# A change to a kernel

A Trainium2 kernel in Tile. Each change is traced through the code before it is run; then its result is given, and at the end why.

## The inputs

From the reference program:

~~~python
D_MODEL = 1024
BATCH = 1
SEQ = 1024
DEPTH = 1
CTX_LEN = 256
GRID_W = 64
MIX_WIDTH = D_MODEL
LRU_WIDTH = MIX_WIDTH // 2
LRU_BLOCK = 64
LRU_HEADS = LRU_WIDTH // LRU_BLOCK
LRU_C = 8.0
SSD_INNER = MIX_WIDTH - LRU_WIDTH
SSD_HEAD_DIM = 64
SSD_HEADS = SSD_INNER // SSD_HEAD_DIM
SSD_GROUPS = 2
SSD_HPG = SSD_HEADS // SSD_GROUPS
SSD_STATE = 128
SSD_CHUNK = 128
SSD_XBC = SSD_INNER + 2 * SSD_GROUPS * SSD_STATE
SSD_DT = 2 * SSD_HEADS
CONV_K = 4
CONV_LEFT = 1
D_FF = 4 * D_MODEL
N_SCAN_COLS = LRU_WIDTH + SSD_XBC + SSD_DT
N_IN_COLS = N_SCAN_COLS + LRU_WIDTH + SSD_INNER
N_MOD = 6
EPS = 1e-6
kernel_name = 'hybrid_rglru_ssd_prefix_dit_block'
~~~

The reference program's inputs, by name, type and shape:

~~~text
x: float32 [1, 1024, 1024]
c: float32 [1, 1024]
ctx: float32 [1, 256, 1024]
c_ctx: float32 [1024]
ada_w: float32 [1, 1024, 6144]
ada_b: float32 [1, 6144]
norm1_g: float32 [1, 1024]
norm2_g: float32 [1, 1024]
w_in: float32 [1, 1024, 2576]
lru_conv_w: float32 [1, 4, 512]
lru_conv_b: float32 [1, 512]
lru_wa: float32 [1, 2, 8, 64, 64]
lru_ba: float32 [1, 2, 512]
lru_wx: float32 [1, 2, 8, 64, 64]
lru_bx: float32 [1, 2, 512]
lru_lambda: float32 [1, 2, 512]
ssd_conv_w: float32 [1, 4, 1024]
ssd_conv_b: float32 [1, 1024]
ssd_dt_bias: float32 [1, 2, 8]
ssd_a_log: float32 [1, 2, 8]
ssd_d: float32 [1, 8]
ssd_norm_g: float32 [1, 512]
w_out: float32 [1, 1024, 1024]
mlp_w1: float32 [1, 1024, 4096]
mlp_w2: float32 [1, 4096, 1024]
final_g: float32 [1024]
~~~

## The kernel

This version passes the check below. Parts that the changes do not touch are left out, as marked.

~~~python
from contextlib import ExitStack
import concourse.bass as bass
import concourse.tile as tile
from concourse import mybir
from concourse._compat import with_exitstack
F32 = mybir.dt.float32
F32R = mybir.dt.float32r
BF16 = mybir.dt.bfloat16
AF = mybir.ActivationFunctionType
ALU = mybir.AluOpType
PSUM = bass.MemoryType.PSUM
DRAM = bass.MemoryType.DRAM
P = 128
D = 1024
NK = 8
NT = 8
NCH = 10
L = 1024
LC = 256
LT = L + LC
BLK = 1286
EPS = 1e-6
EARLY = 400
EARLY_W = 400
ORDER = (
# ... lines 26 to 28 left out
NB = 11
ADA_N = 4
M_E = 15
TICK_K, TICK_5 = range(8), range(8)
M_S = 9
ADA_S = 2
CH_GELU = True
CH_SILU = True
CH_EXP = False
ST_STEP = 14
F32_K = (range(8), range(8), (), ())
RAW2 = (2, 3)
ADA_FIRST = False
EARLY_M = 100
SF_STEP = 16
G_XP = 1
NW = 5
NX_LATE = False
N2_MOD = 9
G2_S = 5
EARLY_C, XP_N = 150, 3
EARLY_G = 0
GW_N = 2
MT_N, WA_N, W1_N, HB_N, SP_N = 8, 2, 7, 10, 5
W2_N, HR_N, EARLY_A, EARLY_B, EARLY_E = 5, 4, 40, 200, 60
X_MID = tuple((f, i) for f in (7, 4) for i in range(4))
X_END = ((7, 0), (7, 1), (4, 0), (7, 2), (4, 1), (7, 3), (4, 2), (4, 3))
G_N = 2
CONV = ((1, 0), (1, 1))
PIECES = ((0, 512), (512, 1024), (1024, 1280))
V_C, V_ADAB, V_N1, V_N2 = 0, 16, 64, 72
V_LCW, V_LCB, V_BA, V_BX, V_LAM = 80, 96, 100, 108, 116
V_SCW, V_SCB, V_NG, V_N = 124, 156, 164, 168
R_DTB, R_ALOG, R_D, R_N = 0, 16, 32, 40
# ... lines 63 to 82 left out
):
    nc = tc.nc
    vec, act, pool, pe = nc.vector, nc.scalar, nc.gpsimd, nc.tensor
    cst = ctx.enter_context(tc.tile_pool(name="cst", bufs=1))
    dram = ctx.enter_context(tc.tile_pool(name="dram", bufs=1, space=DRAM))
    psm = ctx.enter_context(tc.tile_pool(name="psm", bufs=3, space=PSUM))
    psa = ctx.enter_context(tc.tile_pool(name="psa", bufs=2, space=PSUM))
    pst = ctx.enter_context(tc.tile_pool(name="pst", bufs=2, space=PSUM))
    psp = ctx.enter_context(tc.tile_pool(name="psp", bufs=1, space=PSUM))
    def mm_ps(name):
        return psm.tile([P, 512], F32, tag="mm", name=name)
    def a_ps(name):
        return psa.tile([P, 512], F32, tag="a", name=name)
    def t_ps(name):
        return pst.tile([P, 512], F32, tag="t", name=name)
    z_dram = dram.tile([NT, P, 512], F32, name="z_dram")
    y_dram = dram.tile([4, P, L], F32, name="y_dram")
    lg_dram = dram.tile([4, P, L], F32, name="lg_dram")
    g1_dram = dram.tile([1, D], F32, name="g1_dram")
    g2_dram = dram.tile([1, D], F32, name="g2_dram")
    m_dram = dram.tile([NT, P, 2, 512], F32, name="m_dram")
    x1_dram = dram.tile([NT, P, D], F32, name="x1_dram")
    hs_dram = dram.tile([4, 7, P, 4, 512], F32, name="hs_dram")
    fmv = cst.tile([P, V_N], F32, name="fmv")
    nc.sync.dma_start(fmv, fmv_in)
    c5 = cst.tile([P, 3, P], F32, name="c5")
    nc.sync.dma_start(c5, cst_in[:, 0:3, :])
    rowv = cst.tile([P, R_N], F32, name="rowv")
    ident, tri_le, tri_ge = c5[:, 0, :], c5[:, 1, :], c5[:, 2, :]
    sel = cst.tile([P, 2], F32, name="sel")
    vec.tensor_tensor(sel[:4, :], ident[:4, 0:2], ident[:4, 2:4], ALU.add)
    eps = cst.tile([P, 1], F32, name="eps")
    vec.memset(eps, EPS)
    ones = cst.tile([P, P], F32, name="ones")
    vec.memset(ones, 1.0)
    gt_r = cst.tile([P, P], F32R, name="gt_r")
    lt_r = cst.tile([P, P], F32R, name="lt_r")
    last_tab = [None]
    def tab(out_, in_, func, chain=True, **kw):
        ins = act.activation(out_, in_, func, **kw).ins
        if not chain:
            return
        if last_tab[0] is not None:
            tc.add_manual_dep(
                ins,
                last_tab[0].name,
                mybir.DependencyInfo(mybir.DependencyClass.NoSync, mybir.DependencyReason.DATA),
                reason="activation table order",
            )
        last_tab[0] = ins
    def split(hi, lo, src):
        act.copy(hi, src)
        vec.tensor_sub(lo, src, hi.bitcast(F32))
    def softplus(out_, v, n, tmp):
        w, s, q = (tmp[:, j * n : (j + 1) * n] for j in range(3))
        act.activation(w, v, AF.Abs)
        tab(w, w, AF.Exp, scale=-1.0)
        vec.tensor_scalar(s, w, 2.0, None, ALU.add)
        vec.reciprocal(s, s)
        vec.tensor_tensor(s, s, w, ALU.mult)
        vec.tensor_tensor(w, s, s, ALU.mult)
# ... lines 144 to 149 left out
    with ExitStack() as mctx:
        wctx, hctx, cctx, sctx = ExitStack(), ExitStack(), ExitStack(), ExitStack()
        actx, xctx, qctx = ExitStack(), ExitStack(), ExitStack()
        wp = wctx.enter_context(tc.tile_pool(name="wp", bufs=NW, side="right", reuse_waits="tile"))
        wq = qctx.enter_context(tc.tile_pool(name="wq", bufs=1, side="right", reuse_waits="tile"))
        hp = hctx.enter_context(tc.tile_pool(name="hp", bufs=NB, reuse_waits="tile"))
        ap_x = xctx.enter_context(tc.tile_pool(name="ap_x", bufs=1, reuse_waits="tile"))
        def blk(name, dt=F32):
            return hp.tile([P, BLK], dt, tag="b", name=name)
        def up(name, dt=F32, n=512):
            return wq.tile([P, 512], dt, tag="up", name=name, bufs=4)[:, :n]
        def load_split(src, n, name, scale=None, row=None, nk=8):
            res = []
            per = 528 // n
            for q in range(nk // per):
                raw = wp.tile([P, 528], F32, tag="raw", name=f"{name}r{q}", bufs=2)[:, : per * n]
                hi = wp.tile([P, 528], F32R, tag="whi", name=f"{name}h{q}")[:, : per * n]
                lo = wp.tile([P, 528], F32R, tag="wlo", name=f"{name}l{q}")[:, : per * n]
                nc.sync.dma_start(raw, src[:, per * q * n : per * (q + 1) * n])
                if row is not None:
                    for k in range(per):
                        rk = raw[:, k * n : (k + 1) * n]
                        vec.scalar_tensor_tensor(
                            rk, rk, row[:, per * q + k : per * q + k + 1], scale, ALU.mult, ALU.mult
                        )
                elif scale is not None:
                    rv = raw.rearrange("p (k m) -> p k m", k=per)
                    vec.tensor_tensor(rv, rv, scale.unsqueeze(1).to_broadcast([P, per, n]), ALU.mult)
                split(hi, lo, raw)
                for t in range(per):
                    res.append((hi[:, t * n : (t + 1) * n], lo[:, t * n : (t + 1) * n]))
            return res
        sil = cst.tile([P, 16], F32, name="sil")
        tab(sil, fmv[:, V_C : V_C + 16], AF.Silu)
        silr = cst.tile([P, 8, 4], F32R, name="silr")
        silf = cst.tile([P, 8, 4], F32, name="silf")
# ... lines 186 to 191 left out
        def load_x(i):
            t = blk(f"xt{i}")
            src = x[i * P : (i + 1) * P, :] if i < NT else cx[(i - NT) * P : (i - NT + 1) * P, :]
            nc.sync.dma_start(t[:, :D], src)
            xt[i] = t
        ss = cst.tile([P, NCH], F32, name="ss")
        rs = cst.tile([P, NCH], F32, name="rs")
        groups = ((0, 4), (4, 8), (8, 10))
        def norm_x(g):
            lo_i, hi_i = groups[g]
            for i in range(lo_i, hi_i):
                junk = wq.tile([P, 1024], BF16, tag="gw", name=f"sq{i}", bufs=GW_N)
                act.activation(junk, xt[i][:, :D], AF.Square, accum_out=ss[:, i : i + 1])
            tab(rs[:, lo_i:hi_i], ss[:, lo_i:hi_i], AF.Sqrt, bias=eps, scale=1.0 / D)
            vec.reciprocal(rs[:, lo_i:hi_i], rs[:, lo_i:hi_i])
            for i in range(lo_i, hi_i):
                vec.tensor_scalar(xt[i][:, :D], xt[i][:, :D], rs[:, i : i + 1], None, ALU.mult)
        ap_ = actx.enter_context(tc.tile_pool(name="ap", bufs=1, side="right", reuse_waits="tile"))
        def g1_tile(name, dt=F32R):
            return ap_.tile([P, 512], dt, tag="g1", name=name, bufs=16)
        def g2_tile(name, dt=F32R):
            return ap_x.tile([P, 512], dt, tag="g2", name=name, bufs=NK)
# ... lines 214 to 218 left out
        def fetch(step):
            if step >= len(wl_order):
                return
            with tc.high_priority(offset=EARLY_W):
                fetch_now(step)
        def fetch_now(step):
            kind, j = wl_order[step]
            if kind == "zd":
                wts[step] = load_split(w_zd[j], 264, f"wz{j}")
            else:
                wts[step] = load_split(w_fm[fm_index[(kind, j)]], 128, f"w{kind}{j}")
        mod1 = cst.tile([P, 4, 4, 2], F32, name="mod1")
        gsc = cst.tile([P, 4, 2, 2], F32, name="gsc")
        ada_raw = {}
        def ada1_load(b):
            for k in range(NK):
                raw = ada_raw[b, k] = (g2_tile if b in RAW2 else g1_tile)(f"ada1r{b}{k}", F32)
                nc.sync.dma_start(raw, ada_w1[b, k])
        def ada1(b):
# ... lines 238 to 254 left out
            with tc.high_priority(offset=EARLY_M):
                rows = up(f"rows{b}")
                act.copy(rows[:4, :], ps[:4, :])
                ptm = psp.tile([P, 512], F32, tag="p", name=f"ptm{b}")
# ... lines 259 to 277 left out
        ag[0].extend(tuple(ap_.tile([P, 512], F32R, name=f"a{w}0{k}") for w in "hl") for k in range(NK))
        def tok(k, i):
            g, o = (i // 4, i % 4) if i < NT else (2, i - NT)
            return tuple(t[:, o * P : (o + 1) * P] for t in ag[g][k])
        def modulate(hi, lo, src, tmp, scale, bias, k):
            if k % 2:
                act.activation(tmp, src, AF.Identity, bias=bias, scale=scale)
                act.copy(hi, tmp)
            else:
                act.activation(hi, src, AF.Identity, bias=bias, scale=scale)
                vec.tensor_scalar(tmp, src, scale, bias, ALU.mult, ALU.add)
            vec.tensor_sub(lo, tmp, hi.bitcast(F32))
        def norm1_k(g, k):
            lo_i, hi_i = groups[g]
            n = (hi_i - lo_i) * P
            v = 1 if g == 2 else 0
            pt = t_ps(f"pt{g}{k}")
            for i in range(lo_i, hi_i):
                pe.transpose(pt[:, (i - lo_i) * P : (i - lo_i + 1) * P], xt[i][:, k * P : (k + 1) * P], ident)
            tmp = up(f"mt{g}{k}", n=n)
            b, j = k // 2, k % 2
            modulate(*ag[g][k], pt[:, :n], tmp, gsc[:, b, j, v : v + 1], mod1[:, b, j, v : v + 1], k)
# ... lines 300 to 312 left out
        tick, after = [None], [None]
# ... lines 314 to 347 left out
        def in_piece(wt, pi, name):
            a, b = PIECES[pi]
            n = b - a
            ps = mm_ps(f"{name}p{pi}")
            return in_part(ps, wt, pi, n, range(NK)), a, n, ps
        def order(ins, first):
            tc.add_manual_dep(
                ins,
                first.name,
                mybir.DependencyInfo(mybir.DependencyClass.NoSync, mybir.DependencyReason.DATA),
                reason="issue order",
            )
        def pad_tile(name, first, ctx_too=True):
            t = hp.tile([P, BLK], F32, tag="xp", name=name, bufs=XP_N)
            keep = tc.cur_priority
            if conv_prio[0] is not None:
                tc.cur_priority = conv_prio[0] + 1
            ms = pool.memset(t[:, 0:1], 0.0).ins
            order(ms, first)
            if last_conv[0] is not None:
                order(ms, last_conv[0])
            pool.memset(t[:, 1025:1027], 0.0)
            pool.memset(t[:, 1283:1285] if ctx_too else t[:, 1027:1285], 0.0)
            tc.cur_priority = max(keep, tc.cur_priority)
            return t
        NU = 1282
        last_conv, conv_prio = [None], [None]
        def conv(u, src, w, b):
            conv_prio[0] = tc.cur_priority
            with tc.high_priority(offset=EARLY_C):
                last_conv[0] = act.activation(u[:, :NU], src[:, 0:NU], AF.Identity, bias=b, scale=w[:, 0:1]).ins
                for k in range(1, 4):
                    vec.scalar_tensor_tensor(
                        u[:, :NU], src[:, k : k + NU], w[:, k : k + 1], u[:, :NU], ALU.mult, ALU.add
                    )
        negcl = cst.tile([P, 8], F32, name="negcl")
        halfcl = cst.tile([P, 8], F32, name="halfcl")
        nlam = cst.tile([P, 8], F32, name="nlam")
        def lru_params():
            vec.tensor_scalar(nlam, fmv[:, V_LAM : V_LAM + 8], -1.0, None, ALU.mult)
            softplus(negcl, nlam, 8, up("spl"))
            vec.tensor_scalar(halfcl, negcl, 4.0, None, ALU.mult)
            vec.tensor_scalar(negcl, negcl, -8.0, None, ALU.mult)
        def fm_in(name, wt, perm=False, ctx_too=True, mid=None, pre=None):
            box = {}
            def evac(pi, a, n, ps):
                t = box["t"]
                if pi == 2:
                    act.copy(t[:, 1027:1283], ps[:, :n])
                elif perm:
                    dst = t[:, 1:1025].rearrange("p (r c) -> p c r", c=64)
                    act.copy(dst[:, 32 * pi : 32 * pi + 32, :], ps.rearrange("p (c r) -> p c r", r=16))
                else:
                    act.copy(t[:, 1 + a : 1 + a + n], ps[:, :n])
# ... lines 402 to 410 left out
        def lru(f, lxp):
            u = blk(f"u{f}")
            conv(u, lxp, fmv[:, V_LCW + 4 * f : V_LCW + 4 * f + 4], fmv[:, V_LCB + f : V_LCB + f + 1])
            gh = wq.tile([P, 512], F32R, tag="gw", name=f"gh{f}", bufs=GW_N)
            gl = wq.tile([P, 512], F32R, tag="gw", name=f"gl{f}", bufs=GW_N)
            graw = wp.tile([P, 528], F32, tag="raw", name=f"graw{f}", bufs=2)[:, :512]
# ... lines 417 to 421 left out
            for a, b, o in ((0, 512, 0), (512, 1024, 512), (1026, 1282, 1024)):
# ... lines 423 to 425 left out
                for d in range(2):
                    col = 2 * f + d
                    for g, gt in ((0, rr[d]), (1, ii[d])):
                        wsl = slice((2 * d + g) * P, (2 * d + g + 1) * P)
                        bias = fmv[:, (V_BA, V_BX)[g] + col : (V_BA, V_BX)[g] + col + 1]
                        ps = a_ps(f"gp{f}{d}{g}{o}")
                        pe.matmul(ps[:, :n], gh[:, wsl], uh, start=True, stop=False)
                        pe.matmul(ps[:, :n], gh[:, wsl], ul, start=False, stop=False)
                        pe.matmul(ps[:, :n], gl[:, wsl], uh, start=False, stop=True)
                        with tc.high_priority(offset=EARLY_G):
                            tab(gt[:, o : o + n], ps[:, :n], AF.Sigmoid, bias=bias)
            for d in range(2):
                col = 2 * f + d
                aa = blk(f"a{f}{d}")
                tab(aa[:, :LT], rr[d][:, :LT], AF.Exp, scale=negcl[:, col : col + 1])
                tab(rr[d][:, :LT], rr[d][:, :LT], AF.Tanh, scale=halfcl[:, col : col + 1])
                aas.append(aa)
            for d in range(2):
                tab(rr[d][:, :LT], rr[d][:, :LT], AF.Sqrt)
            for d in range(2):
                r, iu, aa = rr[d], ii[d], aas[d]
# ... lines 447 to 474 left out
        dtr = cst.tile([P, NCH, 16], F32, name="dtr")
        def zd_half(hf, wt):
            for i in range(NT):
# ... lines 478 to 484 left out
                zt = wq.tile([P, 264], F32, tag="zt", name=f"zt{hf}{i}", bufs=3)
# ... lines 486 to 492 left out
            if hf == 0:
# ... lines 494 to 500 left out
                zc = wq.tile([P, 264], F32, tag="zt", name="ztc", bufs=3)
# ... lines 502 to 506 left out
        def ssd_conv(j, xp):
            v = blk(f"v{j}")
            conv(v, xp, fmv[:, V_SCW + 4 * j : V_SCW + 4 * j + 4], fmv[:, V_SCB + j : V_SCB + j + 1])
            tab(v[:, :1282], v[:, :1282], AF.Silu, chain=CH_SILU)
            return v
        def ccol(c):
            return c * P if c < NT else 1026 + (c - NT) * P
        b_fm, b_tm, c_fm = [None, None], [None, None], [None, None]
        x_tm = []
        def ssd_b(g, v):
            b_fm[g] = v
            bt = blk(f"btm{g}")
            for c0, c1 in ((0, 4), (4, 8), (8, 10)):
                pt = t_ps(f"bt{g}{c0}")
                for c in range(c0, c1):
                    pe.transpose(pt[:, (c - c0) * P : (c - c0 + 1) * P], v[:, ccol(c) : ccol(c) + P], ident)
                act.copy(bt[:, c0 * P : c1 * P], pt[:, : (c1 - c0) * P])
            b_tm[g] = bt
# ... lines 525 to 544 left out
        def bass_pair(t, at):
            a0 = 384 if at >= 384 else 0
            return t[:, at - a0 : at - a0 + 1024].rearrange("p (j m) -> p j m", j=2)[:, :, a0 : a0 + P]
        def xtm(c, h0, h1):
            o = c * 512 + h0 * 64
            return x_tm[o // 1280][:, o % 1280 : o % 1280 + (h1 - h0) * 64]
        def xtm_runs(c):
            return ((0, 4), (4, 8)) if (c * 512) // 1280 != (c * 512 + 511) // 1280 else ((0, 8),)
        cbt = [None, None]
        cbd = cst.tile([P, NT, 2], F32, name="cbd")
# ... lines 555 to 574 left out
        dtv = cst.tile([P, NCH, 16], F32, name="dtv")
        aneg = cst.tile([P, NCH, 16], F32, name="aneg")
        a_hi = cst.tile([P, NCH, 16], F32R, name="a_hi")
        a_lo = cst.tile([P, NCH, 16], F32R, name="a_lo")
        nea = cst.tile([P, 16], F32, name="nea")
        acs = cst.tile([P, 2, NCH, 8], F32, name="acs")
        etot = cst.tile([P, 2, NCH, 8], F32, name="etot")
        eacs = cst.tile([P, 2, NCH, 8], F32, name="eacs")
        dec = cst.tile([P, 2, NCH, 8], F32, name="dec")
        ddt = cst.tile([P, NT, 8], F32, name="ddt")
        kap = cst.tile([P, NT, 8], F32, name="kap")
        def ssd_dt():
            tab(nea, rowv[:, R_ALOG : R_ALOG + 16], AF.Exp)
            vec.tensor_tensor(
                dtr, dtr, rowv[:, R_DTB : R_DTB + 16].unsqueeze(1).to_broadcast([P, NCH, 16]), ALU.add
# ... lines 590 to 598 left out
            ps = psp.tile([P, 512], F32, tag="p", name="acsp")
# ... lines 600 to 604 left out
            vec.tensor_copy(acs.rearrange(fl), ps[:, 0:160])
            tab(etot.rearrange(fl), ps[:, 160:320], AF.Exp)
            tab(eacs.rearrange(fl), ps[:, 0:160], AF.Exp)
            vec.tensor_tensor(acs.rearrange(fl), ps[:, 160:320], acs.rearrange(fl), ALU.subtract)
            tab(dec.rearrange(fl), acs.rearrange(fl), AF.Exp)
            for d in range(2):
                vec.tensor_tensor(dec[:, d], dec[:, d], dtv[:, :, 8 * d : 8 * d + 8], ALU.mult)
            vec.tensor_tensor(ddt, dtv[:, :NT, 0:8], dtv[:, :NT, 8:16], ALU.subtract)
        def ssd_kap():
            for g in range(2):
                vec.tensor_tensor(
                    kap[:, :, 4 * g : 4 * g + 4],
                    dtv[:, :NT, 8 + 4 * g : 12 + 4 * g],
                    cbd[:, :, g].unsqueeze(2).to_broadcast([P, NT, 4]),
                    ALU.mult,
                )
            vec.tensor_tensor(
                kap, kap, rowv[:, R_D : R_D + 8].unsqueeze(1).to_broadcast([P, NT, 8]), ALU.add
            )
        def bc64(ap8):
            return ap8.unsqueeze(2).to_broadcast([P, 8, 64])
        def heads(a):
            return a.rearrange("p (h m) -> p h m", m=64)
        def h64(ap512):
            return ap512.rearrange("p (h m) -> p h m", h=8)
        xw_tile = up
        def ssd_state(d, c, prev, dst):
            xw = xw_tile(f"xw{d}{c}")
            for h0, h1 in xtm_runs(c):
                vec.tensor_tensor(
                    heads(xw[:, h0 * 64 : h1 * 64]),
                    heads(xtm(c, h0, h1)),
                    dec[:, d, c, h0:h1].unsqueeze(2).to_broadcast([P, h1 - h0, 64]),
                    ALU.mult,
                )
            ps = a_ps(f"st{d}{c}")
            for g in range(2):
                pe.matmul(
                    ps[:, g * 256 : (g + 1) * 256],
                    b_tm[g][:, c * P : (c + 1) * P],
                    xw[:, g * 256 : (g + 1) * 256],
                    start=True,
                    stop=True,
                )
            if prev is None:
                vec.tensor_copy(dst, ps)
            else:
                vec.tensor_tensor(h64(dst), h64(prev), bc64(etot[:, d, c, :]), ALU.mult)
                vec.tensor_tensor(dst, dst, ps, ALU.add)
        def m_groups():
            todo = []
            def product():
                (c, g, d, part), sg, zt = todo.pop(0)
                ins = pe.matmul(
                    sg, (gt_r, lt_r)[d], zt, start=(d == 0 and part == 0), stop=(d == 1 and part == 1)
                ).ins
                if after[0] is not None:
                    order(ins, after[0])
                if d and part:
                    m_group(c, g, sg)
            for c in range(NT):
                for g in range(2):
                    for d in range(2):
                        for part, src in ((0, a_hi), (1, a_lo)):
# ... lines 669 to 673 left out
                            zt = wq.tile([P, 512], F32R, tag="gw", name=f"z{c}{g}{d}{part}", bufs=GW_N)
                            pool.affine_select(
                                zt.rearrange("p (h l) -> p h l", h=4),
                                src[:, c, hs].bitcast(F32).unsqueeze(2).to_broadcast([P, 4, P]),
# ... lines 678 to 684 left out
                            yield
            while todo:
                product()
                yield
        def m_group(c, g, sg):
            dd = up(f"dd{c}{g}").rearrange("p (h l) -> p h l", h=4)
            pool.affine_select(
                dd,
                ddt[:, c, 4 * g : 4 * g + 4].unsqueeze(2).to_broadcast([P, 4, P]),
                pattern=[[0, 4], [1, P]],
                compare_op=ALU.is_ge,
                fill=0.0,
                base=0,
                channel_multiplier=-1,
            )
            gm = up(f"gm{c}{g}").rearrange("p (h l) -> p h l", h=4)
            tab(gm.rearrange("p h l -> p (h l)"), sg, AF.Exp, chain=CH_EXP)
            for h in range(4):
                vec.scalar_tensor_tensor(
                    gm[:, h, :],
                    dd[:, h, :],
                    dtv[:, c, 8 + 4 * g + h : 8 + 4 * g + h + 1],
                    gm[:, h, :],
                    ALU.add,
                    ALU.mult,
                )
            cb = cbt[g][:, c * P : (c + 1) * P].unsqueeze(1).to_broadcast([P, 4, P])
            vec.tensor_tensor(gm, gm, cb, ALU.mult)
            nc.sync.dma_start(m_dram[c, :, g, :], gm.rearrange("p h l -> p (h l)"))
        ss2 = cst.tile([P, NT, 2], F32, name="ss2")
        def pad(name, n):
            return hp.tile([P, BLK], F32, tag="xp", name=name, bufs=XP_N)[:, :n]
        def y_chunk(c, prev_f, prev_b, sz, yv):
            yd = t_ps(f"yd{c}")
            gm = blk(f"gm{c}")[:, :1024] if c < G_XP else sp.tile([P, 1024], F32, tag="gm", name=f"gm{c}", bufs=3)
            nc.sync.dma_start(gm, m_dram[c].rearrange("p g m -> p (g m)"))
            for hh in range(8):
                pe.matmul(
                    yd[:, hh * 64 : (hh + 1) * 64],
                    gm[:, hh * P : (hh + 1) * P],
                    xtm(c, hh, hh + 1),
                    start=True,
                    stop=True,
                )
            t2 = sp.tile([P, 512], F32, tag="tt", name=f"t2{c}", bufs=3)
            for h in range(8):
                hs = slice(h * 64, (h + 1) * 64)
                act.activation(t2[:, hs], xtm(c, h, h + 1), AF.Identity, scale=kap[:, c, h : h + 1])
            vec.tensor_tensor(yv, yd, t2, ALU.add)
            for d, prev in ((0, prev_f), (1, prev_b)):
                yo = a_ps(f"yo{c}{d}")
                for g in range(2):
                    pe.matmul(
                        yo[:, g * 256 : (g + 1) * 256],
                        c_fm[g][:, c * P : (c + 1) * P],
                        prev[:, g * 256 : (g + 1) * 256],
                        start=True,
                        stop=True,
                    )
                t = sp.tile([P, 512], F32, tag="tt", name=f"tt{c}{d}", bufs=3)
                vec.tensor_tensor(h64(t), h64(yo), bc64(eacs[:, d, c, :]), ALU.mult)
                vec.tensor_tensor(yv, yv, t, ALU.add)
            vec.tensor_tensor(yv, yv, sz, ALU.mult)
            for g in range(2):
                junk = t[:, g * 256 : (g + 1) * 256]
                act.activation(
                    junk, yv[:, g * 256 : (g + 1) * 256], AF.Square, accum_out=ss2[:, c, g : g + 1]
                )
        mod2 = cst.tile([P, 2, 8], F32, name="mod2")
        gsc2 = cst.tile([P, 8], F32, name="gsc2")
        aaccs = {}
        def ada2(unit):
            n, k = unit // 8, unit % 8
            if k == 0:
                aaccs[n] = wq.tile([P, 512], F32, tag="aacc", name=f"aacc{n}")
                vec.memset(aaccs[n], 0.0)
                nc.sync.dma_start(aaccs[n][0:1, :], ada_b2[n : n + 1, :])
            acc = aaccs[n]
            raw = wq.tile([P, 512], F32, tag="araw", name=f"ada2r{n}{k}", bufs=2)
            nc.sync.dma_start(raw, ada_w[k * P : (k + 1) * P, n * 512 : (n + 1) * 512])
            vec.scalar_tensor_tensor(acc, raw, sil[:, 2 * k : 2 * k + 1], acc, ALU.mult, ALU.add)
            if k < 7:
                return
            pv = psp.tile([P, 512], F32, tag="p", name=f"pv{n}")
            if n < 2:
                pe.matmul(pv[:1, :], ones[:, 0:1], acc, start=True, stop=True)
                gb = wq.tile([P, 512], F32, tag="araw", name=f"gb{n}", bufs=2)
                act.copy(gb[0:1, :], pv[0:1, :])
                nc.sync.dma_start(g1_dram[:, n * 512 : (n + 1) * 512], gb[0:1, :])
            else:
                for j in range(4):
                    pe.matmul(pv[:, j : j + 1], acc[:, j * P : (j + 1) * P], ones[:, 0:1], start=True, stop=True)
                v, k0 = (n - 2) // 2, 4 * (n % 2)
                vec.tensor_copy(mod2[:, v, k0 : k0 + 4], pv[:, :4])
                if n == 5:
                    vec.scalar_tensor_tensor(
                        gsc2, mod2[:, 1, :], 1.0, fmv[:, V_N2 : V_N2 + 8], ALU.add, ALU.mult
                    )
        def lg_in(f, wt):
            yl = pad(f"yl{f}", BLK) if f < XP_N else blk(f"yl{f}")
            ld = nc.sync.dma_start(yl[:, :L], y_dram[f]).ins
            for pi in range(2):
                first, a, n, ps = in_piece(wt, pi, f"lg{f}")
                if pi == 0:
                    order(ld, first)
                ge = up(f"ge{f}{pi}")
                with tc.high_priority(offset=EARLY):
                    tab(ge, ps, AF.Gelu_apprx_tanh, chain=CH_GELU)
                vec.tensor_tensor(yl[:, a : a + n], yl[:, a : a + n], ge, ALU.mult)
            return yl
        gens = [fm_in(f"lx{f}", wts[f], True, pre=(ins0[f], 0, 512, ps0[f])) for f in range(2)]
        lxps, ylg = {}, []
        for f in range(2):
            lxps[f] = next(gens[f])
        for k in range(NK):
            norm1_k(1, k)
        for f in range(2):
            next(gens[f])
        for k in range(NK):
            norm1_k(2, k)
        for f in range(2):
            next(gens[f])
        fetch(2)
        fetch(3)
        lru_params()
        lru(0, lxps[0])
        pend = lambda: lru(1, lxps[1])
        units = iter(range(48))
        for step, (kind, j) in enumerate(wl_order):
            if step < 2:
                continue
            nxt = None
            if kind == "lg":
                if j == 0:
                    xctx.close()
                ylg.append(lg_in(j, wts[step]))
            elif kind == "zd":
                zd_half(j, wts[step])
                nxt = ssd_dt if j == 0 else None
            else:
                gen = fm_in(f"{kind}{j}", wts[step], kind == "lx", kind != "C", pend)
                pend = None
                for xp in gen:
                    pass
                if kind == "lx":
                    nxt = lambda j=j, xp=xp: lru(j, xp)
                elif kind == "B":
                    nxt = lambda j=j, xp=xp: ssd_b(j, ssd_conv(4 + j, xp))
                elif kind == "C":
                    def nxt(j=j, xp=xp):
                        c_fm[j] = ssd_conv(6 + j, xp)
                        ssd_cb(j)
                else:
                    nxt = lambda j=j, xp=xp: ssd_x(j, ssd_conv(j, xp))
            fetch(step + 2)
            if pend is not None:
                pend()
            pend = nxt
            if step == M_S:
                tick[0] = m_groups()
            if step == M_E:
                after[0] = None
                for _ in tick[0]:
                    pass
            for _ in range(ADA_N if step >= ADA_S else 0):
                u = next(units, None)
                if u is not None:
                    ada2(u)
            if step == ST_STEP:
                stp = xctx.enter_context(tc.tile_pool(name="stp", bufs=1, reuse_waits="tile"))
                prev_b = [stp.tile([P, 512], F32, name=f"pb{c}") for c in range(NT)]
                ssd_kap()
                sb0 = up("sb0")
                ssd_state(1, 9, None, sb0)
                ssd_state(1, 8, sb0, prev_b[7])
                for c in range(7, 0, -1):
                    ssd_state(1, c, prev_b[c], prev_b[c - 1])
            if step == SF_STEP:
                sf0, cur = up("sf0"), blk("sfc1")[:, :512]
                ssd_state(0, 8, None, sf0)
                ssd_state(0, 9, sf0, cur)
        actx.close()
        qctx.close()
        catp = cctx.enter_context(tc.tile_pool(name="catp", bufs=8, side="right", reuse_waits="tile"))
        sp = sctx.enter_context(tc.tile_pool(name="sp", bufs=1, side="right", reuse_waits="tile"))
        g1_bc = sp.tile([P, D], F32, name="g1_bc")
        nc.sync.dma_start(g1_bc, g1_dram[0].partition_broadcast(P))
        def wo_load(q):
            return load_split(w_out[q, :, :1024], 256, f"wo{q}", scale=g1_bc[:, q * 256 : (q + 1) * 256], nk=4)
        cat_l = []
        for f in range(4):
            hi = catp.tile([P, L], F32R, tag="cl", name=f"clh{f}")
            lo = catp.tile([P, L], F32R, tag="cl", name=f"cll{f}")
            split(hi, lo, ylg[f][:, :L])
            cat_l.append((hi, lo))
        wo_0 = wo_load(0)
        def xw_tile(name):
            return sp.tile([P, 512], F32, tag="xw", name=name, bufs=2)
        cat_s = []
        rs2 = cst.tile([P, NT, 2], F32, name="rs2")
        for q in range(4):
            zb = sp.tile([P, 1024], F32, tag="zb", name=f"zb{q}", bufs=2)
            nc.sync.dma_start(
                zb.rearrange("p (j m) -> p j m", j=2),
                z_dram[2 * q : 2 * q + 2].rearrange("j p m -> p j m"),
            )
            tab(zb, zb, AF.Silu)
            ybs = []
            for c in (2 * q, 2 * q + 1):
                o = (c % 2) * 512
                yb = sp.tile([P, 512], F32, tag="yb", name=f"yb{c}", bufs=3)
                ybs.append(yb)
                y_chunk(c, cur, prev_b[c], zb[:, o : o + 512], yb)
                if c < NT - 1:
                    nxt_s = sp.tile([P, 512], F32, tag="sf", name=f"sf{c}", bufs=2)
                    ssd_state(0, c, cur, nxt_s)
                    cur = nxt_s
            sl = slice(2 * q, 2 * q + 2)
            tab(rs2[:, sl], ss2[:, sl], AF.Sqrt, bias=eps, scale=1.0 / 256)
            vec.reciprocal(rs2[:, sl], rs2[:, sl])
            for c in (2 * q, 2 * q + 1):
                yb = ybs[c % 2]
                for g in range(2):
                    ysl = yb[:, g * 256 : (g + 1) * 256]
                    act.activation(ysl, ysl, AF.Identity, scale=rs2[:, c, g : g + 1])
                pt = t_ps(f"yt{c}")
                for k in range(4):
                    pe.transpose(pt[:, k * P : (k + 1) * P], yb[:, k * P : (k + 1) * P], ident)
                act.copy(prev_b[c], pt)
                cat_s.append(prev_b[c])
        def wo_mm(ps, i, wt, cat):
            for k in range(4):
                hi, lo = cat(i, k)
                wh, wl = wt[k]
                pe.matmul(ps, hi, wh, start=(k == 0), stop=False)
                pe.matmul(ps, hi, wl, start=False, stop=False)
                pe.matmul(ps, lo, wh, start=False, stop=(k == 3))
        def cat_lru(i, k):
            return tuple(t[:, i * P : (i + 1) * P] for t in cat_l[k])
        for q in range(4):
            cs = slice(q * 256, (q + 1) * 256)
            wt = wo_0 if q == 0 else wo_load(q)
            for j in range(NT // 2):
                xr = sp.tile([P, 2, 256], F32, tag="xr", name=f"xr{q}{j}", bufs=3)
                nc.sync.dma_start(
                    xr, x[2 * j * P : (2 * j + 2) * P, cs].rearrange("(i p) m -> p i m", p=P)
                )
                ps = mm_ps(f"wo{q}{j}")
                for i in range(2):
                    wo_mm(ps[:, i * 256 : (i + 1) * 256], 2 * j + i, wt, cat_lru)
                vec.tensor_tensor(xr, xr, ps.rearrange("p (i m) -> p i m", i=2), ALU.add)
                nc.sync.dma_start(x1_dram[2 * j : 2 * j + 2, :, cs].rearrange("i p m -> p i m"), xr)
        ng = fmv[:, V_NG : V_NG + 4]
        wnx = load_split(w_out[0, :, 1024:], 256, "ws0", scale=g1_bc[:, 0:256], row=ng, nk=4)
        sctx.close()
        csp = sctx.enter_context(tc.tile_pool(name="csp", bufs=1, side="right", reuse_waits="tile"))
        cat_sp = []
        for i in range(NT):
            hi, lo = (csp.tile([P, 512], F32R, name=f"cs{w}{i}") for w in "hl")
            split(hi, lo, cat_s[i])
            cat_sp.append((hi, lo))
        xctx.close()
        hctx.close()
        x1ctx = ExitStack()
        xp_ = x1ctx.enter_context(tc.tile_pool(name="xp", bufs=1, reuse_waits="tile"))
        g_bc = xp_.tile([P, 768], F32, name="g_bc")
        nc.sync.dma_start(g_bc, g1_dram[0, 256:].partition_broadcast(P))
        x1 = []
        for i in range(NT):
            t = xp_.tile([P, D], F32, tag="x1", name=f"x1_{i}", bufs=NT)
            nc.sync.dma_start(t, x1_dram[i])
            x1.append(t)
        def cat_ssd(i, k):
            return tuple(t[:, k * P : (k + 1) * P] for t in cat_sp[i])
        ssa = cst.tile([P, NT], F32, name="ssa")
        ssb = cst.tile([P, NT], F32, name="ssb")
        rs1 = cst.tile([P, NT], F32, name="rs1")
        for q in range(4):
            cs = slice(q * 256, (q + 1) * 256)
            nxt_w = None
            if q < 3:
                cn = slice(q * 256, (q + 1) * 256)
                nxt_w = load_split(w_out[q + 1, :, 1024:], 256, f"ws{q + 1}", scale=g_bc[:, cn], row=ng, nk=4)
            for i in range(NT):
                ps = mm_ps(f"ws{q}{i}")
                wo_mm(ps[:, :256], i, wnx, cat_ssd)
                vec.tensor_tensor(x1[i][:, cs], x1[i][:, cs], ps[:, :256], ALU.add)
                if q >= 2:
                    part = slice(0, 768) if q == 2 else cs
                    junk = xp_.tile([P, 768], BF16, tag="junk", name=f"sq1{q}{i}")
                    acc_ = (ssa if q == 2 else ssb)[:, i : i + 1]
                    act.activation(junk[:, : part.stop - part.start], x1[i][:, part], AF.Square, accum_out=acc_)
                    if q == 2:
                        vec.tensor_scalar(acc_, acc_, 1.0 / D, eps, ALU.mult, ALU.add)
                    else:
                        tab(rs1[:, i : i + 1], acc_, AF.Sqrt, bias=ssa[:, i : i + 1], scale=1.0 / D)
                        vec.reciprocal(rs1[:, i : i + 1], rs1[:, i : i + 1])
                    nc.sync.dma_start(x1_dram[i][:, part], x1[i][:, part])
            wnx = nxt_w
        sctx.close()
        cctx.close()
        wctx.close()
        mctx_m, alctx, awctx = ExitStack(), ExitStack(), ExitStack()
        tp = mctx.enter_context(tc.tile_pool(name="tp", bufs=14, side="right", reuse_waits="tile"))
        aw = awctx.enter_context(tc.tile_pool(name="aw", bufs=1, side="right", reuse_waits="tile"))
        mt = mctx_m.enter_context(tc.tile_pool(name="mt", bufs=1, reuse_waits="tile"))
        def op_tile(name, dt=F32R):
            return tp.tile([P, 2048], dt, tag="t", name=name)
        PORD = (1, 5, 6, 3, 2, 7, 4)
        hb = {j: (op_tile(f"hbh{j}"), op_tile(f"hbl{j}")) for j in PORD}
        def put(j, kk, src):
            hi, lo = (t[:, kk * 512 : (kk + 1) * 512] for t in hb[j])
            split(hi, lo, src)
        def norm2(hf, k, t=None):
            pt = t_ps(f"h2t{hf}{k}")
            for i in range(4):
                pe.transpose(pt[:, i * P : (i + 1) * P], x1[4 * hf + i][:, k * P : (k + 1) * P], ident)
            if t is None:
                t = mt.tile([P, 512], F32, tag="m", name=f"nb{hf}{k}", bufs=MT_N)
            sc, sh = gsc2[:, k : k + 1], mod2[:, 0, k : k + 1]
            if (k + hf) % N2_MOD != 0 or N2_MOD == 9:
                act.activation(t, pt, AF.Identity, bias=sh, scale=sc)
            else:
                vec.tensor_scalar(t, pt, sc, sh, ALU.mult, ALU.add)
            return t
        for i in range(4):
            vec.tensor_scalar(x1[i], x1[i], rs1[:, i : i + 1], None, ALU.mult)
        b1 = []
        for k in range(NK):
            b1.append(norm2(0, k))
            put(1 if k < 4 else 2, k % 4, b1[k])
        NPR = 16
        def wa_split(p, j, src):
            hi = aw.tile([P, 512], F32R, tag="wh", name=f"wah{p}{j}", bufs=WA_N)
            lo = aw.tile([P, 512], F32R, tag="wl", name=f"wal{p}{j}", bufs=WA_N)
            with tc.high_priority(offset=EARLY_A):
                split(hi, lo, src)
            return hi, lo
        def w1_blk(p, b):
            r = aw.tile([P, 512], F32, tag="raw", name=f"w1r{p}{b}", bufs=W1_N)
            nc.sync.dma_start(r, w1[p, :, b * 512 : (b + 1) * 512])
            return r
        def product(ps, w, j, first, last):
            hi, lo = hb[j]
            kw = {} if first and last else {"skip_group_check": True}
            for kk in range(4):
                ks = slice(kk * P, (kk + 1) * P)
                cs = slice(kk * 512, (kk + 1) * 512)
                pe.matmul(ps, w[0][:, ks], hi[:, cs], start=(first and kk == 0), stop=False, **kw)
                pe.matmul(ps, w[0][:, ks], lo[:, cs], start=False, stop=False, **kw)
                pe.matmul(ps, w[1][:, ks], hi[:, cs], start=False, stop=(kk == 3), **kw)
        def al_tile(tag, name, bufs):
            return al.tile([P, 512], F32, tag=tag, name=name, bufs=bufs)
        def relu2(t, src):
            act.activation(t, src, AF.Relu)
            act.activation(t, t, AF.Square)
        def h_out(p, j, t):
            nc.sync.dma_start(hs_dram[p // 4, PORD.index(j), :, p % 4, :], t)
        def finish4(p, xps, a22, h11, h12, h22, s2):
            product(xps, wa_split(p, 4, a22), 4, False, True)
            h21 = al_tile("h", f"h21{p}", HB_N)
            relu2(h21, xps)
            h_out(p, 2, h21)
            s4 = al_tile("h", f"s4{p}", HB_N)
            vec.tensor_sub(s4, h21, s2)
            h_out(p, 3, s4)
        def sp_copy(name, src):
            t = aw.tile([P, 512], F32, tag="sp", name=name, bufs=SP_N)
            act.copy(t, src)
            return t
        def w2_load(c, r_, s_):
            if bl is None:
                t = hrp.tile([P, 2048], F32, tag="h", name=f"w2{c}{r_}{s_}")
            else:
                t = bl.tile([P, 2048], F32, tag="w", name=f"w2{c}{r_}{s_}", bufs=W2_N)
            src = w2[c, r_].rearrange("p q m -> p q m")[:, :, s_ * 512 : (s_ + 1) * 512]
            nc.sync.dma_start(t.rearrange("p (q m) -> p q m", q=4), src)
            return t
        def b_split(name, src):
            hi, lo = op_tile(f"{name}h"), op_tile(f"{name}l")
            split(hi, lo, src)
            return hi, lo
        def h_raw(c, j):
            t = hrp.tile([P, 2048], F32, tag="h", name=f"hr{c}{j}")
            nc.sync.dma_start(t.rearrange("p (q m) -> p q m", q=4), hs_dram[c, PORD.index(j)])
            return t
        def h_load(c, j):
            t = h_raw(c, j)
            return b_split(f"ho{c}{j}", t)
        g2t = []
        def ada_g2(step):
            if step == 0:
                g2t.extend(hrp.tile([P, 2048], F32, tag="h", name=f"g2t{j}") for j in range(3))
                nc.sync.dma_start(g2t[0][:, 1024:], ada_b2[6:8, :].rearrange("n m -> (n m)").partition_broadcast(P))
            a, raw = g2t[0][:, :1024], g2t[1 + step % 2]
            if step < 4:
                src = ada_w[2 * step * P : (2 * step + 2) * P, 3 * D : 4 * D]
                nc.sync.dma_start(raw.rearrange("p (k m) -> p k m", k=2), src.rearrange("(k p) m -> p k m", p=P))
                for t in range(2):
                    k, r = 2 * step + t, raw[:, t * 1024 : (t + 1) * 1024]
                    sk = sil[:, 2 * k : 2 * k + 1]
                    if k == 0:
                        vec.tensor_scalar(a, r, sk, None, ALU.mult)
                    else:
                        vec.scalar_tensor_tensor(a, r, sk, a, ALU.mult, ALU.add)
            else:
                hs = slice((step - 4) * 512, (step - 3) * 512)
                pv = psp.tile([P, 512], F32, tag="p", name=f"pg{step}")
                pe.matmul(pv[:1, :], ones[:, 0:1], a[:, hs], start=True, stop=True)
                row = g2t[0][0:1, 1024 + hs.start : 1024 + hs.stop]
                vec.tensor_tensor(row, row, pv[0:1, :], ALU.add)
                nc.sync.dma_start(g2_dram[:, hs], row)
        pend4 = al = bl = hrp = None
        early = {p: [w1_blk(p, b) for b in (0, 1)] for p in range(2)}
        early[0] += [w1_blk(0, b) for b in (2, 3)]
        xe, ye = [], []
        for p in range(2):
            xe.append(mm_ps(f"x{p}"))
            product(xe[p], wa_split(p, 1, early[p][0]), 1, True, False)
            ye.append(psp.tile([P, 512], F32, tag="p", name="y0") if p == 0 else a_ps("y1"))
# ... lines 1105 to 1107 left out
        bx = [xp_.tile([P, D], F32, tag="x1", name=f"bx{j}", bufs=NT) for j in range(4)]
# ... lines 1109 to 1116 left out
        sa0 = aw.tile([P, 512], F32, tag="raw", name="sa0", bufs=W1_N)
# ... lines 1118 to 1122 left out
        s4a0 = aw.tile([P, 512], F32, tag="raw", name="s4a0", bufs=W1_N)
# ... lines 1124 to 1140 left out
        hrp = mctx.enter_context(tc.tile_pool(name="hrp", bufs=HR_N, reuse_waits="tile"))
        al = alctx.enter_context(tc.tile_pool(name="al", bufs=1, reuse_waits="tile"))
        raws = early[0]
        for p in range(NPR):
# ... lines 1145 to 1157 left out
            else:
                sa = aw.tile([P, 512], F32, tag="raw", name=f"sa{p}", bufs=W1_N)
# ... lines 1160 to 1173 left out
                s4a = aw.tile([P, 512], F32, tag="raw", name=f"s4a{p}", bufs=W1_N)
# ... lines 1175 to 1219 left out
        bl = mctx.enter_context(tc.tile_pool(name="bl", bufs=1, reuse_waits="tile"))
        acc = {}
        def bank(side, i, name):
            if side == 0:
                return mm_ps(name) if i < 3 else psp.tile([P, 512], F32, tag="p", name=name)
            return a_ps(name) if i < 2 else t_ps(name)
        def b_product(ps, i, h, w, first, last):
            kw = {} if first and last else {"skip_group_check": True}
            for q in range(4):
                hs = slice(q * 512 + i * P, q * 512 + (i + 1) * P)
                ws = slice(q * 512, (q + 1) * 512)
                pe.matmul(ps, h[0][:, hs], w[0][:, ws], start=(first and q == 0), stop=False, **kw)
                pe.matmul(ps, h[0][:, hs], w[1][:, ws], start=False, stop=False, **kw)
                pe.matmul(ps, h[1][:, hs], w[0][:, ws], start=False, stop=(q == 3), **kw)
        touched = set()
        ssf = cst.tile([P, NT, 2], F32, name="ssf")
        rsf = cst.tile([P, NT], F32, name="rsf")
        residual = set()
        def to_residual(r_, s_):
            if (r_, s_) not in CONV:
                return
            residual.add((r_, s_))
            cs = slice(s_ * 512, (s_ + 1) * 512)
            t = hrp.tile([P, 2048], F32, tag="h", name=f"xo{r_}{s_}")
            tv = t.rearrange("p (i m) -> p i m", i=4)
            nc.sync.dma_start(tv, x1_dram[4 * r_ : 4 * r_ + 4, :, cs].rearrange("i p m -> p i m"))
            av = acc[r_, s_].rearrange("p (i m) -> p i m", i=4)
            vec.tensor_tensor(av, av, g2_bc[:, cs].unsqueeze(1).to_broadcast([P, 4, 512]), ALU.mult)
            vec.tensor_tensor(av, av, tv, ALU.add)
        def acc_add(r_, s_, i, ps, last=False):
            if (r_, s_) not in acc:
                acc[r_, s_] = op_tile(f"acc{r_}{s_}", F32)
            sl = acc[r_, s_][:, i * 512 : (i + 1) * 512]
            cs = slice(s_ * 512, (s_ + 1) * 512)
            if (r_, s_, i) not in touched:
                touched.add((r_, s_, i))
                act.copy(sl, ps)
            elif (r_, s_) in residual:
                t = bl.tile([P, 512], F32, tag="g", name=f"g{r_}{s_}{i}", bufs=G_N)
                vec.tensor_tensor(t, ps, g2_bc[:, cs], ALU.mult)
                vec.tensor_tensor(sl, sl, t, ALU.add)
            else:
                vec.tensor_tensor(sl, sl, ps, ALU.add)
            if last:
                if (r_, s_) not in residual:
                    n = r_ * 4 + i
                    t = bl.tile([P, 512], F32, tag="g", name=f"xr{r_}{s_}{i}", bufs=G_N)
                    nc.sync.dma_start(t, x1_dram[n, :, cs])
                    vec.tensor_tensor(sl, sl, g2_bc[:, cs], ALU.mult)
                    vec.tensor_tensor(sl, sl, t, ALU.add)
                t = bl.tile([P, 512], F32, tag="g", name=f"q{r_}{s_}{i}", bufs=G_N)
                n = r_ * 4 + i
                act.activation(t, sl, AF.Square, accum_out=ssf[:, n, s_ : s_ + 1])
        def end_tile(r_, i):
            n = r_ * 4 + i
            ri = rsf[:, n : n + 1]
            vec.tensor_tensor(ri, ssf[:, n, 0:1], ssf[:, n, 1:2], ALU.add)
            tab(ri, ri, AF.Sqrt, bias=eps, scale=1.0 / D)
            vec.reciprocal(ri, ri)
            for s_ in range(2):
                cs = slice(s_ * 512, (s_ + 1) * 512)
                o = acc[r_, s_][:, i * 512 : (i + 1) * 512]
                vec.scalar_tensor_tensor(o, o, ri, fg_bc[:, cs], ALU.mult, ALU.mult)
                nc.sync.dma_start(out[n * P : (n + 1) * P, cs], o)
        g2_bc = bl.tile([P, D], F32, name="g2_bc")
        nc.sync.dma_start(g2_bc, g2_dram[0].partition_broadcast(P))
        fg_bc = bl.tile([P, D], F32, name="fg_bc")
        nc.sync.dma_start(fg_bc, fg_in.partition_broadcast(P))
        NC4 = 4
        for c in range(NC4):
# ... lines 1290 to 1313 left out
            t1 = bl.tile([P, 2048], F32, tag="w", name=f"bt1{c}", bufs=W2_N)
# ... lines 1315 to 1342 left out
            t4 = bl.tile([P, 2048], F32, tag="w", name="bt40", bufs=W2_N) if c == 0 else b21
            vec.tensor_sub(t4, b21, t1)
            w4 = b_split(f"wo{c}4", t4)
            def x7(i):
                b_product(xb[i], i, h7, w7, False, False)
                acc_add(1, 1, i, xb[i], end)
            def x4(i):
                b_product(xb[i], i, h4, w4, False, True)
                acc_add(1, 0, i, xb[i], end)
                if end:
                    end_tile(1, i)
# ... lines 1354 to 1359 left out
    def fm(v):
        return np.asarray(v).reshape(-1, P).T
# ... lines 1362 to 1365 left out
    cc = np.stack([g["c"][0], g["c_ctx"]], 1).reshape(8, P, 2).transpose(1, 0, 2).reshape(P, 16)
# ... lines 1367 to 1430 left out
def kernel(**inputs):
# ... lines 1432 to 1438 left out
    for name, a in _layout(inputs).items():
        arrays[f"in_{name}_dram"] = a
        args.append(
            nc.dram_tensor(f"in_{name}_dram", a.shape, _mybir.dt.from_np(a.dtype), kind="ExternalInput").ap()
        )
    args.append(nc.dram_tensor("out_0_dram", (L, D), F32, kind="ExternalOutput").ap())
# ... lines 1445 to 1450 left out
~~~

## The check

Each version is built for the chip and then run in the instruction-level simulator with its race detector on. The run must end, and the outputs must be finite and agree with the reference within bounds. A version can fail by a data race, a semaphore race, a deadlock, NaN or inf, wrong values, a read of memory that it has not written, or a refusal by the build. The simulator fills memory that was never written with NaN and refuses most reads of bytes that still belong to an earlier tile. Tile gives a tile its slot at its first write; tiles of one tag take their slots in the order in which the code first writes them, while other ready work may be reordered; a deadlock over slots is found when the kernel is built.

## Change 1, to the kernel above

~~~diff
--- before.py
+++ after.py
@@ -900,8 +900,8 @@
                     ssd_state(0, c, cur, nxt_s)
                     cur = nxt_s
             sl = slice(2 * q, 2 * q + 2)
-            tab(rs2[:, sl], ss2[:, sl], AF.Sqrt, bias=eps, scale=1.0 / 256)
-            vec.reciprocal(rs2[:, sl], rs2[:, sl])
+            vec.tensor_scalar(rs2[:, sl], ss2[:, sl], 1.0 / 256, EPS, ALU.mult, ALU.add)
+            pool.tensor_scalar(rs2[:, sl], rs2[:, sl], -0.5, None, ALU.pow)
             for c in (2 * q, 2 * q + 1):
                 yb = ybs[c % 2]
                 for g in range(2):
~~~

### Trace

1. The diff has one hunk, in the `for q in range(4)` loop after the two `y_chunk` calls.
   - Removed: `tab(rs2[:, sl], ss2[:, sl], AF.Sqrt, bias=eps, scale=1.0 / 256)` on ScalarE, a member of the `last_tab` chain, and `vec.reciprocal` in place on `rs2[:, sl]`.
   - Added: `vec.tensor_scalar(rs2[:, sl], ss2[:, sl], 1.0 / 256, EPS, ALU.mult, ALU.add)` on VectorE, and `pool.tensor_scalar(rs2[:, sl], rs2[:, sl], -0.5, None, ALU.pow)` on GpSimd.
   - Buffers: `rs2` and `ss2`, both `cst.tile([P, NT, 2], F32)`. No tag, PSUM bank or pool changes.

2. Shapes. `sl = slice(2 * q, 2 * q + 2)`, so `rs2[:, sl]` is [128, 2, 2], four fp32 per partition. For q=0 it covers chunks 0 and 1, for q=1 chunks 2 and 3, for q=3 chunks 6 and 7. NT is 8, so the last slice ends at 8, inside the tile. Input and output shapes match in both new instructions.

3. Are the bytes of `ss2[:, sl]` written before the first new read? `y_chunk` ends with `act.activation(junk, ..., AF.Square, accum_out=ss2[:, c, g : g + 1])` for g 0 and 1. The loop `for c in (2 * q, 2 * q + 1)` runs `y_chunk` on both chunks before `sl` is formed. At q=0, elements (0,0), (0,1), (1,0), (1,1) are written; at q=3 those of chunks 6 and 7. All four operands are covered. The writer is ScalarE and the reader is now VectorE; Tile tracks the read-after-write and emits the semaphore. Closed.

4. Is the value the same? The old code gave 1/sqrt(ss2/256 + eps), with `eps` a tile set by `vec.memset(eps, EPS)`. The new first instruction gives ss2 * (1/256) + EPS, EPS being the module constant 1e-6. The second raises it to -0.5. The argument is a sum of squares scaled, plus 1e-6, so strictly positive; pow of zero or a negative number cannot occur. The old Sqrt carried tens of ULP of error; a pow of ordinary accuracy stays well inside such a tolerance. Values agree.

5. Is the scalar form legal? `vec.tensor_scalar(acc_, acc_, 1.0 / D, eps, ALU.mult, ALU.add)` mixes an immediate and a pointer; here both are immediates, as in `vec.tensor_scalar(s, w, 2.0, None, ALU.add)` for one. Two fp32 immediates raise no dtype question. The second call has op0 `ALU.pow` with -0.5 and no second operand, the same form as `vec.tensor_scalar(nlam, ..., -1.0, None, ALU.mult)`.

6. May GpSimd run it? Its operands are `rs2`, from pool `cst`, which has no `space=` and so is SBUF. The ban in the Trainium skill's "PSUM — Partial Sum Buffer" on GpSimd touching PSUM is not met. All operands are fp32 at 4-byte offsets: 2q*2*4 = 16q bytes. Does the engine accept `pow`? The Trainium skill does not say whether GpSimd's tensor_scalar takes pow. No printed line uses ALU.pow, so this remains the unconfirmed item; the name is an ALU operation and float dtype is in and out, which gives no stated ground for refusal.

7. In-place hazards. VectorE writes `rs2[:, sl]`, GpSimd reads and overwrites it, and then `act.activation(ysl, ysl, AF.Identity, scale=rs2[:, c, g : g + 1])` reads it on ScalarE. Each link crosses engines, and Tile adds a wait for each. Within GpSimd the in-place pass is elementwise with equal patterns, so each core reads and writes only its own 16 partitions. The Pool work ahead of this loop consists of `pool.affine_select` and `pool.memset` on other tiles. The cross-core staleness rule needs a different core's partitions, which does not arise.

8. The removed `tab` took a link from the activation chain. `last_tab[0]` now stays at `tab(zb, zb, AF.Silu)` of the same q, and the next q's Silu is ordered behind that. These are NoSync edges for table order only; data order is tracked separately. After q=3 the next chain member is `tab(rs1[:, i : i + 1], acc_, AF.Sqrt, ...)`, ordered after the last Silu. Is a wrong table possible? Per the skill's ScalarE page, the back end puts a load before every activation that needs one, so order affects cost only.

9. Could a cycle appear? New GpSimd instruction at q waits on VectorE, which waits on ScalarE Squares of q. GpSimd's earlier work, the `m_groups` selects, was drained at `step == M_E` with `for _ in tick[0]: pass`, before this phase in code order. Those selects rotate tag "gw", whose readers are matmuls traced before this loop. Nothing they need depends on `rs2`. `yb` has bufs=3 with two live per q; at q=1 the fourth tile `yb3` waits for release of `yb0`, whose last readers are transposes after the scaling of q=0. That path existed before with ScalarE and VectorE and now runs through GpSimd, with no back edge.

10. Space. No tile is added, so no sum is needed. `eps` is still read elsewhere, so no tile becomes unread.

11. Forecast. No fault was found. The riskiest new access is the GpSimd in-place pow on `rs2[:, sl]`: its input is fully written by the new `vec.tensor_scalar` line, strictly positive by the added EPS, and in SBUF by the `cst` pool. The remaining doubt is acceptance of pow on that engine. A pass is expected.

Verdict before the run: it passes the check (chance of passing: 86 in 100).

### Result

The version was refused by the build.

~~~text
AssertionError: tensor_scalar on nc.gpsimd: op0=pow and op1=bypass must each be one of bypass, add, subtract, mult, max, min, is_equal, is_gt, is_ge, is_le, is_lt, the Pool engine's TENSOR_SCALAR op set (neuron-cc: NCC_IXCG966 "Instruction engine check failed (Pool)"; a bit-vector op pair is a Vector-engine-only form there, NCC_IBIR766). not_equal and the bit-vector ops run on nc.vector.tensor_scalar; divide, pow, mod and abs_max on neither engine's tensor_scalar
  line 1446, in kernel: kernel_body(tc, *args)
  line 904, in kernel_body: pool.tensor_scalar(rs2[:, sl], rs2[:, sl], -0.5, None, ALU.pow)
~~~

## Trying a fix

The build stops at line 904, `pool.tensor_scalar(rs2[:, sl], rs2[:, sl], -0.5, None, ALU.pow)`, a line the change added: op0=pow lies outside the Pool set listed in the message, and the message says that pow runs on neither engine's `tensor_scalar`. Moving the line to `vec` would therefore be refused too. No other printed line uses `ALU.pow`. The repair tried here supplies (ss2/256 + EPS)^-0.5 without pow and without returning `AF.Sqrt` to the loop's table chain. Kept in fp32, the variance can give a seed from its bit pattern, 1597463007 - bits/2, on VectorE; three Newton steps, y *= 1.5 - 0.5*x*y*y, need only mult and add, both in the Pool set. `ddt`, last read in `m_group`, serves as scratch, so no space is added.

~~~diff
--- before.py
+++ after.py
@@ -901,6 +901,19 @@
                     cur = nxt_s
             sl = slice(2 * q, 2 * q + 2)
-            vec.tensor_scalar(rs2[:, sl], ss2[:, sl], 1.0 / 256, EPS, ALU.mult, ALU.add)
-            pool.tensor_scalar(rs2[:, sl], rs2[:, sl], -0.5, None, ALU.pow)
+            vec.tensor_scalar(ss2[:, sl], ss2[:, sl], 1.0 / 256, EPS, ALU.mult, ALU.add)
+            vec.tensor_scalar(
+                rs2[:, sl].bitcast(mybir.dt.int32),
+                ss2[:, sl].bitcast(mybir.dt.int32),
+                -0.5,
+                1597463007.0,
+                ALU.mult,
+                ALU.add,
+            )
+            nr = ddt[:, sl, 0:2]
+            for _ in range(3):
+                pool.tensor_tensor(nr, rs2[:, sl], rs2[:, sl], ALU.mult)
+                pool.tensor_tensor(nr, nr, ss2[:, sl], ALU.mult)
+                pool.tensor_scalar(nr, nr, -0.5, 1.5, ALU.mult, ALU.add)
+                pool.tensor_tensor(rs2[:, sl], rs2[:, sl], nr, ALU.mult)
             for c in (2 * q, 2 * q + 1):
                 yb = ybs[c % 2]
~~~

Pow is gone, and each Pool operation left is mult or add on SBUF fp32. The seed is off by at most about 3.5 percent; three steps bring that down to fp32 rounding, and rounding the integer near 1e9 in fp32 costs only tens of units in the last place of the seed. The shapes are all [128, 2, 2]. The new risk is the int32 view as both input and output of `tensor_scalar`, and the chain of dependent Pool instructions. A pass is likely. Chance of passing: 84 in 100.

The patched version passed the check.

The run confirms that the build accepts the int32 seed on VectorE and the mult and add steps on GpSimd, and that the outputs stay within bounds; the patched version was not run on a chip. The patch cures the fault for the check. It gives up the single power instruction for thirteen per `q`, and overwrites `ss2[:, sl]` and part of `ddt`; left-out lines might read `ddt` later, but the pass speaks against that. The step count and the choice of engine were not tested alone.

## Why change 1 failed

The rule comes from the build's message: a `tensor_scalar` is accepted per engine and ALU operation, and on GpSimd both op0 and op1 must be in the Pool set that it lists. Memory, shape, values and order play no part. Before the change the root was a ScalarE activation and the inverse a `vec.reciprocal`, so no `tensor_scalar` carried an operation other than mult or add in the printed code.

On a chip. The build refuses this version, so no program exists and nothing reaches a chip.

The trace in hindsight. Step 6 went wrong. It asked the right question, noted that no printed line uses `ALU.pow`, and then closed it with "which gives no stated ground for refusal", taking the absence of a rule as permission. Step 5 fell short earlier: the operands do have the form of `vec.tensor_scalar(nlam, ..., -1.0, None, ALU.mult)`, but that line is on VectorE and uses mult, so the likeness vouches for neither the engine nor the op and does not show that the call is legal. The printed code showed the signs: every printed `tensor_scalar` is on `vec` with mult or add, and the printed GpSimd compute calls are only memset and affine_select. The pairing was new in both engine and opcode, and an 86 per cent pass was too high for it.

Step 4's "a pow of ordinary accuracy" assumed a pow that this form does not have. Step 9's statement that the selects rotate tag "gw" with matmuls as readers holds only for the `zt` tiles: the select on `dd` in `m_group` writes a tile of tag "up", which VectorE reads in `vec.scalar_tensor_tensor`; this has no part in the refusal. The ordering and data checks do not bear on the refusal, and the patched version, which keeps the path from VectorE through GpSimd to ScalarE, passed them.

To carry over. When a change moves an elementwise op to GpSimd or brings in an ALU op that the kernel never used, check that the exact triple of engine, instruction and op is known to be accepted; pow in `tensor_scalar` is refused on both engines here, while mult and add on GpSimd build.
